# A change to a kernel

A Trainium2 kernel in raw Bass. Each change is traced through the code before it is run; then its result is given, and at the end why.

## The inputs

From the reference program:

~~~python
D_MODEL = 1024
BATCH = 1
SEQ = 1024
DEPTH = 1
CHUNK = 64
N_MIXERS = 3
N_HEADS = 16
HEAD_DIM = D_MODEL // N_HEADS
Q_BLOCK = 128
SG_CHUNK = 128
SG_WIDTH = D_MODEL
SG_GROUPS = 8
SG_GROUP_DIM = SG_WIDTH // SG_GROUPS
CONV_WIDTH = 31
D_FF = 4 * D_MODEL
N_A = (DEPTH + 2) // N_MIXERS
N_B = (DEPTH + 1) // N_MIXERS
N_C = DEPTH // N_MIXERS
EPS = 1e-6
D_MIX = D_MODEL
D_POOL = D_MIX // 4
POOL_WINDOWS = (2, 4, 8, 16)
N_POOL_GROUPS = len(POOL_WINDOWS)
POOL_GROUP = D_POOL // N_POOL_GROUPS
D_RWKV = D_MIX - D_POOL
HEAD_SIZE = 64
N_RWKV_HEADS = D_RWKV // HEAD_SIZE
D_DECAY_LORA = 64
D_AAA_LORA = 64
D_GATE_LORA = 128
D_RWKV_IN = 3 * D_RWKV + D_DECAY_LORA + D_AAA_LORA + D_GATE_LORA
D_IN = D_POOL + D_RWKV_IN
N_GROUPS = 4
EXPERTS_PER_GROUP = 8
N_EXPERTS = N_GROUPS * EXPERTS_PER_GROUP
TOP_K = 2
D_EXPERT = D_MODEL // 4
ROW_BLOCK = 128
LN_EPS = 1e-5
LNX_EPS = 64e-5
DEEPNORM_ALPHA = (2.0 * DEPTH) ** 0.25
DEEPNORM_BETA = (8.0 * DEPTH) ** -0.25
def setup_inputs(seed=0):
    out = dict(first_inputs(seed))
    for name, value in second_inputs(seed + 1).items():
        if name != "x":
            out[name + "_2"] = value
    return out
def setup_inputs(seed=0):
    import zlib
    import numpy as np
    out = dict(_drawn_inputs(seed))
    spreads = {}
    factors = {'norm_mix': 4.219,
     'fox_q_norm': 5.695,
     'fox_k_norm': 6.257,
     'a0_2': 4.622,
     'k_k_2': 23.644,
     'k_a_2': 3.193,
     'lnx_b_2': 28.92,
     'ln1_b_2': 3.768,
     'router_group_b_2': 4.998,
     'router_expert_b_2': 7.635,
     'ln2_b_2': 5.52,
     'w_up_2': 4.148,
     'lnx_g_2': 3.401}
    for name, (base, spread) in spreads.items():
        noise = np.random.default_rng([zlib.crc32(name.encode()), seed]).standard_normal(out[name].shape)
        drawn = base * np.exp(spread * noise) if base else spread * noise
        out[name] = __import__('jax').numpy.asarray(drawn.astype(out[name].dtype))
    for name, factor in factors.items():
        out[name] = (out[name] * factor).astype(out[name].dtype)
    return out
~~~

## The kernel

This version passes the check below. Parts that the changes do not touch are left out, as marked.

~~~python
from contextlib import ExitStack
import concourse.bass as bass
from concourse import mybir
F32 = mybir.dt.float32
BF16 = mybir.dt.bfloat16
I32 = mybir.dt.int32
U32 = mybir.dt.uint32
ALU = mybir.AluOpType
ACT = mybir.ActivationFunctionType
AX = mybir.AxisListType
P = 128
S = 1024
D = 1024
TT = S // P
# ... lines 15 to 18 left out
QKV = 3 * D
# ... lines 20 to 23 left out
    def __init__(self, nc, tag):
        self.nc, self.tag, self.stack = nc, tag, ExitStack()
# ... lines 26 to 30 left out
    def sb(self, name, shape, dt=F32):
        return self.stack.enter_context(self.nc.sbuf_tensor(f"{self.tag}_{name}", shape, dt))
    def ps(self, name, shape, dt=F32):
        return self.stack.enter_context(self.nc.psum_tensor(f"{self.tag}_{name}", shape, dt))
    def sem(self, name):
        handle = self.stack.enter_context(self.nc.semaphore(f"{self.tag}_{name}"))
        USED.append(handle)
        return handle
# ... lines 39 to 53 left out
    ident = scope.sb("ident", [P, P])
    ones = scope.sb("ones", [P, P])
    cumul = scope.sb("cumul", [P, P])
# ... lines 57 to 80 left out
        last = nc.tensor.matmul(pmod[:, m:m + 1], lhsT=acc[m // KT][:, (m % KT) * P:(m % KT + 1) * P],
                                rhs=ones[:, 0:1], start=True, stop=True)
# ... lines 83 to 100 left out
        acc = main[:, 0:2, 2 * D:3 * D]
        cols_in = s.sem("cols_in")
        x_in = [s.sem("x_in0"), s.sem("x_in1")]
# ... lines 104 to 209 left out
def stage_qkv(nc, hT, wf, fb, wf_in, w_qkv, qk_gain, main, sums, ss, f_rows, gates, norm, gain):
    CHUNKS = QKV // QN
# ... lines 212 to 223 left out
        ps = s.ps("ps", [P, 8, NB])
# ... lines 225 to 231 left out
        gain_in, mm, taken, part, squared, summed = (s.sem(n) for n in "gain_in mm taken part squared summed".split())
# ... lines 233 to 237 left out
        steps = [(c, i, name) for c in range(CHUNKS) for i in range(4) for name in order(i)]
# ... lines 239 to 362 left out
                def gather(c, i):
                    dve.wait_ge(taken, 4 * c + i + 1)
                    add(c, i, "c11", block_of(c, i, "c11"), "m2", first_copy)
                    add(c, i, "u2", u2, "m6", first_copy)
                    dve.wait_ge(part, part_at(c, i, "u2"))
                    if c < NORMED:
                        reduce_squares(c, i, "c11")
                    add(c, i, "u3", u3, "m7", u2)
                    add(c, i, "u4", u2, "m5", u2)
                    dve.wait_ge(part, part_at(c, i, "u3"))
                    add(c, i, "c22", block_of(c, i, "c22"), "m5", u3)
                    add(c, i, "c21", block_of(c, i, "c21"), "m4", u3)
                    if c < NORMED:
                        reduce_squares(c, i, "c22")
                        reduce_squares(c, i, "c21")
                    dve.wait_ge(part, part_at(c, i, "u4"))
                    add(c, i, "c12", block_of(c, i, "c12"), "m3", u2)
                    if c < NORMED:
                        reduce_squares(c, i, "c12")
                    dve.wait_ge(part, part_at(c, i, "c12"))
# ... lines 383 to 448 left out
    def __init__(self):
        self.at = {}
# ... lines 451 to 459 left out
        p, pos = g // TT, g % TT
# ... lines 461 to 476 left out
def stage_attention(nc, x, xres, qkv, norm, gain, tail, f_rows, w_ada, w_o, silu, ada_acc, ident, ident16, future16):
    first = attention_turns()
    with Scope(nc, "att") as s:
# ... lines 480 to 505 left out
        with nc.Block() as block:
# ... lines 507 to 530 left out
            def _(pe):
# ... lines 532 to 540 left out
                def scores(g):
# ... lines 542 to 544 left out
                    for c in range(parts_of(g)):
# ... lines 546 to 550 left out
                        for h in range(2):
                            hp = slice(h * HD, (h + 1) * HD)
                            ins = nc.tensor.matmul(score[:, 2 * (m % 2) + h, 0:n * P].rearrange("p (a b) -> p a b", b=P),
# ... lines 554 to 572 left out
                def with_v(g):
                    p, pos, i = g // TT, g % TT, tile_of(g)
# ... lines 575 to 596 left out
                for g in range(STEPS):
                    p, pos = g // TT, g % TT
# ... lines 599 to 614 left out
            def _(dve):
# ... lines 616 to 641 left out
                def out_rows(p, half):
# ... lines 643 to 661 left out
                for g in range(STEPS):
                    p, pos = g // TT, g % TT
# ... lines 664 to 682 left out
            def _(act):
# ... lines 684 to 702 left out
                def exps(g, h):
                    p, pos, i = g // TT, g % TT, tile_of(g)
# ... lines 705 to 713 left out
                for g in range(STEPS):
                    p, pos = g // TT, g % TT
# ... lines 716 to 752 left out
def finish_pass(nc, dve, C, gate, xres, t1, ended, base, copied):
    m1, m5, m6, m7, m2, m4, m3 = (C[:, i, :] for i in range(7))
    done = [0]
# ... lines 756 to 759 left out
    def row(c, t, n, from_step):
        cs = slice(n * NB, (n + 1) * NB)
        dve.wait_ge(ended, from_step)
        scaled = step(nc.vector.tensor_tensor(c, c, gate[:, cs], ALU.mult))
# ... lines 764 to 793 left out
def stage_out_mlp(nc, main, tail, early, w1, w2, w_head, xres, ada_acc, b_ada, cols, modc, gates, ones, ident):
# ... lines 795 to 799 left out
    with Scope(nc, "mlp") as s:
# ... lines 801 to 805 left out
        ps = s.ps("ps", [P, 8, NB])
# ... lines 807 to 823 left out
        mm, gated, added = s.sem("mm"), s.sem("gated"), s.sem("added")
        sq_done, var_ok, root, rstd_ok, xn_done, turned, h_taken = (
            s.sem(n) for n in "sq_done var_ok root rstd_ok xn_done turned h_taken".split())
        x_turned, x_taken, head_in = s.sem("x_turned"), s.sem("x_taken"), s.sem("head_in")
        w1_in = [s.sem(f"w1_in{n}") for n in range(2)]
        w2_in = [s.sem(f"w2_in{n}") for n in range(4)]
        up, down, taken, part, squared = s.sem("up"), s.sem("down"), s.sem("taken"), s.sem("part"), s.sem("squared")
# ... lines 831 to 854 left out
        def slot(j):
# ... lines 856 to 870 left out
        with nc.Block() as block:
# ... lines 872 to 912 left out
            def _(pe):
# ... lines 914 to 989 left out
                def down_product(g, j, name):
# ... lines 991 to 995 left out
                    T, S = down_sum[j % 2][0:3], down_sum[j % 2][3]
# ... lines 997 to 1118 left out
            def _(dve):
                def sums_of(n):
                    A11, A12, A21, A22 = (w1s[:, n % 2, k0:k0 + HK, f * P:(f + 1) * P]
                                          for f, k0 in ((0, 0), (0, HK), (1, 0), (1, HK)))
                    S = [sums[n % 2][:, i, :].rearrange("p (k f) -> p k f", k=HK) for i in range(4)]
# ... lines 1124 to 1156 left out
                def gather(n, j):
                    dve.wait_ge(taken, n + 1)
                    add(n, "u2", u2, "m6", first_copy)
                    dve.wait_ge(part, part_at(n, "u2"))
                    add(n, "u3", u3, "m7", u2)
                    add(n, "u4", u4, "m5", u2)
                    dve.wait_ge(part, part_at(n, "u3"))
                    add(n, "c22", c22, "m5", u3)
                    square(n, 2 * j + 1, QB, c22, "c22")
                    add(n, "c11", corner, "m2", first_copy)
                    square(n, 2 * j, 0, corner, "c11")
                    dve.wait_ge(squared, square_at(n, "c11"))
                    add(n, "c21", corner, "m4", u3)
                    square(n, 2 * j + 1, 0, corner, "c21")
                    dve.wait_ge(squared, square_at(n, "c21"))
                    add(n, "c12", corner, "m3", u4)
                    square(n, 2 * j, QB, corner, "c12")
                    dve.wait_ge(squared, square_at(n, "c12"))
                def down_sums(g, j, i, x):
                    at = FPAIRS * g + j
                    T, S = down_sum[j % 2][0:3], down_sum[j % 2][3]
# ... lines 1178 to 1291 left out
class Steps:
    def __init__(self, sem, names):
        self.sem, self.names = sem, names.split()
    def at(self, i, name):
        return i * len(self.names) + self.names.index(name) + 1
class Early:
    def __init__(self, scope, par_all):
        self.par_all = par_all
        self.ws = scope.sb("ws", [P, 3, KT, P])
        self.up = scope.sb("up", [P, 3, P])
        self.gains = scope.sb("gains", [P, PAIRS * P])
        self.cst = scope.sb("cst", [P, 4 + LEVELS + 1, WIN])
        self.head_of = scope.sb("head_of", [P, 2])
        self.keep = scope.sb("keep", [P, 2 * P])
def stage_pool(nc, main, tail, early, head_cols, pool_w, inv_count, lora_in, gate, xres, y_dram, ident, pre, A):
    PAD = 16
    LORA, POOLED = (3, 2), (1, 0)
    GROUP_ORDER = LORA + POOLED
    with Scope(nc, "pool") as s:
# ... lines 1311 to 1314 left out
        ps = s.ps("ps", [P, 8, NB])
        ws = early.rearrange("p (n k c) -> p n k c", n=4, k=KT)
# ... lines 1317 to 1319 left out
        acc = main[:, 6:8, 0:PAD + S]
# ... lines 1321 to 1323 left out
        mm, copied, cleared, ended = s.sem("mm"), s.sem("copied"), s.sem("cleared"), s.sem("ended")
        x_turned, x_taken, v, mapped, pooled, scaled, lora, bent = (
            s.sem(n) for n in "x_turned x_taken vector_step mapped pooled scaled lora bent".split())
        def place(half, n):
# ... lines 1328 to 1414 left out
                def done(ins):
                    step[0] += 1
                    ins.then_inc(v, 1)
                    dve.wait_ge(v, step[0])
# ... lines 1419 to 1460 left out
def stage_rwkv(nc, ps, main, tail, early, pre, w_rkv, lora_up, ln_rows, lora_in, w_mix, ident):
    UT = 2 * P
    UNITS = PAIRS * WPAIRS
    NW = UT // WIN
# ... lines 1465 to 1467 left out
    with Scope(nc, "rwkv") as s:
        ws, up, par_all, gains, cst, head_of, keep = pre.ws, pre.up, pre.par_all, pre.gains, pre.cst, pre.head_of, pre.keep
        xT, mixT = main[:, :, 2 * D:3 * D], main[:, :, 0:D]
# ... lines 1471 to 1533 left out
        def rows(e):
# ... lines 1535 to 1544 left out
        def each_unit(eng, body, around_last=None):
# ... lines 1546 to 1553 left out
        with nc.Block() as block:
# ... lines 1555 to 1917 left out
            def _(dve):
                tt, ts, stt = nc.vector.tensor_tensor, nc.vector.tensor_scalar, nc.vector.scalar_tensor_tensor
# ... lines 1920 to 1926 left out
                def body(q, col, new_pair, prev, win, nxt):
# ... lines 1928 to 1943 left out
                    def get(steps, unit, name, exists):
                        if exists:
                            wait(dve, steps, unit, name)
# ... lines 1947 to 2066 left out
def layer_norm_steps(nc, dve, src, stats, mv, g_row, b_row, n, done, root_ready, rooted):
# ... lines 2068 to 2072 left out
    done(nc.vector.reciprocal(mv[:, 2:3], mv[:, 2:3]))
# ... lines 2074 to 2076 left out
GROUPS = 4
PER_GROUP = 8
EXPERTS = GROUPS * PER_GROUP
D_EXP = D // 4
LOGITS = GROUPS + EXPERTS
MAX_MORE = S // P - 1
OVERFLOW = 2 * S // P - 1
BLOCKS = EXPERTS + OVERFLOW
# ... lines 2085 to 2106 stand in the diff
        ei = s.sb("ei", [P, 2, TT])
# ... lines 2108 to 2133 stand in the diff
                sp.dma_start(wr[:], w_router).then_inc(c_in, 16)
                sp.dma_start(br[:], b_router.partition_broadcast(P)).then_inc(c_in, 16)
                sp.dma_start(cnt[:], counts_in.partition_broadcast(P)).then_inc(c_in, 16)
                for n in range(AHEAD):
                    sp.dma_start(gu[n], w_gu[n]).then_inc(g_in, 16)
                    sp.dma_start(dn[n], w_d[n]).then_inc(g_in, 16)
                for t in range(TT):
                    sp.wait_ge(h_ready, t + 1)
                    sp.dma_start(h_dram[t * P:(t + 1) * P, :], hres[:, t, :]).then_inc(h_out, 16)
                sp.wait_ge(h_out, 16 * TT)
                sp.wait_ge(g_in, 32 * AHEAD)
            @block.tensor
            def _(pe):
# ... lines 2147 to 2151 left out
                def turn(t):
                    pe.wait_ge(h_ready, t + 1)
                    if t:
                        pe.wait_ge(taken, 2 * t)
# ... lines 2156 to 2159 left out
                def logits(t):
                    pe.wait_ge(taken, 2 * t + 2)
# ... lines 2162 to 2167 left out
                def count(t):
# ... lines 2169 to 2172 left out
                    last = nc.tensor.matmul(out, lhsT=cumul[:], rhs=both[:, t, :], start=True, stop=(t == 0))
                    if t:
                        last = nc.tensor.matmul(out, lhsT=ones[:], rhs=sums[:, t, :], start=False, stop=True)
                    if t == TT - 1:
# ... lines 2177 to 2182 stand in the diff
                        pe.wait_ge(mm_taken, t - 1)
                    mix(t, 0, range(KT))
                    mix(t, 1, range(0, 4))
                    turn(t - 1)
                    mix(t, 1, range(4, KT)).then_inc(mm, 1)
# ... lines 2188 to 2204 stand in the diff
                    act.wait_ge(turned, t + 1)
                    if t >= 2:
                        act.wait_ge(logit, t - 1)
                    for c in range(2):
                        nc.scalar.copy(hT[:, t % 2, 4 * c:4 * c + 4, :],
                                       ps[:, 4 + c, :].rearrange("p (k t) -> p k t", k=4)).then_inc(taken, 1)
# ... lines 2211 to 2216 left out
                act.wait_ge(exp_in, 2)
                nc.scalar.activation(gx[:], gx[:], ACT.Exp).then_inc(exps, 1)
                nc.scalar.activation(soft[:, 0, :], soft[:, 0, :], ACT.Exp).then_inc(exps, 1)
                act.wait_ge(exps, 2)
# ... lines 2221 to 2226 stand in the diff
                tt, ts, stt, red, ttr = (nc.vector.tensor_tensor, nc.vector.tensor_scalar, nc.vector.scalar_tensor_tensor,
                                         nc.vector.tensor_reduce, nc.vector.tensor_tensor_reduce)
                def done(ins):
                    step[0] += 1
                    ins.then_inc(v, 1)
                    dve.wait_ge(v, step[0])
                def normalise(t):
                    b = 2 * (t % 2)
                    h = hres[:, t, :]
                    dve.wait_ge(mm, t + 1)
# ... lines 2237 to 2240 left out
                    dve.sem_inc(h_ready, 1)
# ... lines 2242 to 2246 left out
                iota_g, iota_e, iota_p = cnt[:, IG:IG + GROUPS], cnt[:, IE:IE + EXPERTS], cnt[:, IOTA:IOTA + P]
                limits = cnt[:, IJ:IJ + MAX_MORE]
                def route(t):
# ... lines 2250 to 2252 left out
                    gl, el = lg[:, t, 0:GROUPS], lg[:, t, GROUPS:]
                    first_max(gl, iota_g, g4[:, 0, :], top[:, t, 0:1], top[:, t, 3:4], g4[:, 1, :])
                    done(ts(gx[:, t, :], gl, top[:, t, 0:1], None, ALU.subtract))
                    by_group = em[:].rearrange("p (g e) -> p g e", g=GROUPS)
                    done(tt(by_group, el.rearrange("p (g e) -> p g e", g=GROUPS),
                            g4[:, 1, :].unsqueeze(2).to_broadcast([P, GROUPS, PER_GROUP]), ALU.mult))
                    done(ts(g4[:, 2, :], g4[:, 1, :], -1.0, FAR, ALU.add, ALU.mult))
                    done(tt(by_group, by_group, g4[:, 2, :].unsqueeze(2).to_broadcast([P, GROUPS, PER_GROUP]), ALU.add))
                    first_max(em[:], iota_e, e32[:], top[:, t, 1:2], ei[:, 0, t:t + 1], oh[:, 0, t, :])
                    done(stt(out=em[:], in0=oh[:, 0, t, :], scalar=-3.0 * FAR, in1=em[:], op0=ALU.mult, op1=ALU.add))
# ... lines 2263 to 2268 stand in the diff
                    for c in range(2):
# ... lines 2270 to 2281 stand in the diff
                done(nc.vector.memset(row[:, 2, :], 1.0))
                for t in range(TT):
                    normalise(t)
# ... lines 2285 to 2287 left out
                        route(t - 1)
                    if t >= 2:
                        find_slot(t - 2)
# ... lines 2291 to 2297 stand in the diff
                done(red(row[:, 1, :], more[:], AX.X, ALU.add))
# ... lines 2299 to 2307 stand in the diff
                done(tt(blk[:, 0], blk[:, 0], turns[:], ALU.add))
                done(tt(blk[:, 0], blk[:, 0], ei[:], ALU.subtract))
# ... lines 2310 to 2336 stand in the diff
        idx = s.sb("idx", [P, NW], I32)
        xT = s.sb("xT", [P, 2, KT, P])
        sil = s.sb("sil", [P, 2, D_EXP])
        hid = s.sb("hid", [P, 2, D_EXP])
        hT = s.sb("hT", [P, 2, 2, P])
        y = s.sb("y", [P, 2, D])
# ... lines 2343 to 2348 stand in the diff
        class Ring:
            pass
        pipe, more = Ring(), Ring()
        for ring, tag in ((pipe, "p"), (more, "o")):
# ... lines 2353 to 2359 stand in the diff
        r_in, g_in = s.sem("r_in"), [s.sem(f"g_in{n}") for n in range(RING)]
        weighed, scaled, summed, added, centre, squared, rooted, inverse, shifted, ready, stored = (s.sem(n) for n in (
# ... lines 2362 to 2367 stand in the diff
            def _(sp):
                def load(b, n):
                    sp.dma_start(gu[n], w_gu[b]).then_inc(w_in[n], 16)
                    sp.dma_start(dn[n], w_d[b]).then_inc(w_in[n], 16)
# ... lines 2372 to 2375 left out
                for n in range(2):
                    sp.dma_start(rows[:, n, :], ln_rows[n].partition_broadcast(P)).then_inc(r_in, 16)
                for n in range(2):
                    sp.sem_inc(w_in[n], 32)
                    sp.wait_ge(x_in[n], 16)
# ... lines 2381 to 2391 left out
                with sp.Fori(0, OVERFLOW) as b:
                    with sp.If(b < n_over):
                        e = sp.value_load(over[0:1, bass.ds(b, 1)], min_val=0, max_val=EXPERTS - 1)
                        sp.wait_ge(more.downed, b + 1)
                        sp.dma_start(gu[0], w_gu[e]).then_inc(o_w_in, 16)
                        sp.dma_start(dn[0], w_d[e]).then_inc(o_w_in, 16)
# ... lines 2398 to 2401 left out
                        sp.sem_inc(o_stored, 1)
                for t in range(TT):
                    sp.wait_ge(ready, t + 1)
                    sp.dma_start(out_rows[t * P:(t + 1) * P, :], hres[:, t, :]).then_inc(stored, 16)
                sp.wait_ge(stored, 16 * TT)
            @block.gpsimd
# ... lines 2408 to 2420 stand in the diff
                        pool.sem_inc(gate, 1)
                        gather(NW * j + n, n, bass.ds(NW * j + n, 1))
                pool.wait_ge(pipe.x_turned, EXPERTS)
                n_over = number_of_overflow(pool)
# ... lines 2425 to 2430 stand in the diff
                        pool.sem_inc(gate, 1)
                        nc.gpsimd.indirect_dma_start(out=xg[:, 0, :], out_offset=None, in_=h_dram,
                                                     in_offset=bass.IndirectOffsetOnAxis(ap=idx[:, 0:1], axis=0)
                                                     ).then_inc(o_x_in, 16)
                        pool.wait_ge(o_y_out, 16 * b + 16)
                        pool.sem_inc(gate, 1)
                for n in range(2):
                    pool.wait_ge(y_out[n], 16 * (EXPERTS // 2 + 1))
                pool.sem_inc(gate, 1)
                for t in range(TT):
                    if t >= RING:
                        pool.wait_ge(summed, t - RING + 1)
                    for c in range(2):
                        nc.gpsimd.indirect_dma_start(out=yg[:, t % RING, c, :], out_offset=None, in_=y_dram,
                                                     in_offset=bass.IndirectOffsetOnAxis(ap=dest[:, c, t:t + 1], axis=0)
                                                     ).then_inc(g_in[t % RING], 16)
            @block.tensor
            def _(pe):
# ... lines 2449 to 2468 left out
                def p_turn_x(b, n, turn):
                    pe.wait_ge(x_in[n], 16 * turn)
                    pe.wait_ge(pipe.x_taken, b + 1)
                    turn_x(pipe, b, n)
                def p_up(b, n, turn):
                    pe.wait_ge(w_in[n], 32 * turn)
                    pe.wait_ge(pipe.x_taken, b + 2)
# ... lines 2476 to 2495 left out
                pe.sem_inc(pipe.gated, 2)
                pe.sem_inc(pipe.h_turned, 2)
                pe.sem_inc(pipe.downed, 2)
                pe.sem_inc(more.downed, 1)
                pe.sem_inc(more.x_turned, 1)
# ... lines 2501 to 2510 left out
                for b in range(EXPERTS - NW, EXPERTS):
                    if b + 1 < EXPERTS:
                        p_up(b + 1, (b + 1) % NW, EXPERTS // NW)
                    p_turn_h(b, b % NW)
# ... lines 2515 to 2526 stand in the diff
                        up(more, b, 0)
                        pe.wait_ge(more.hidden, b + 1)
                        turn_h(more, b, 0)
                        pe.wait_ge(more.h_taken, b + 1)
                        down(more, b, 0)
                pe.wait_ge(weighed, 2 * TT)
                for t in range(TT):
                    weigh_rows(t)
            @block.scalar
            def _(act):
                def take_x(ring, b, n):
                    nc.scalar.copy(xT[:, n % 2, :, :].rearrange("p a b -> p (a b)"),
                                   px[:].rearrange("p a b -> p (a b)")).then_inc(ring.x_taken, 1)
# ... lines 2540 to 2555 left out
                act.sem_inc(pipe.x_taken, 1)
                act.sem_inc(pipe.y_taken_a, 1)
# ... lines 2558 to 2592 left out
            def _(dve):
# ... lines 2594 to 2613 left out
                def finish(t):
                    dve.wait_ge(rooted, t + 1)
                    nc.vector.reciprocal(mv[:, t, 3:4], mv[:, t, 3:4]).then_inc(inverse, 1)
                    dve.wait_ge(inverse, t + 1)
# ... lines 2618 to 2623 stand in the diff
                nc.vector.memset(eps[:], LN_EPS).then_inc(scaled, 1)
                for t in range(TT):
                    nc.vector.tensor_scalar(hres[:, t, :], hres[:, t, :], ALPHA, None, ALU.mult).then_inc(scaled, 1)
                dve.sem_inc(pipe.hidden, 2)
                dve.sem_inc(pipe.h_taken, 2)
                dve.sem_inc(pipe.y_taken_v, 1)
                dve.sem_inc(y_out[0], 16)
                dve.sem_inc(y_out[1], 16)
                dve.sem_inc(o_stored, 1)
# ... lines 2633 to 2638 left out
                        p_take_y(b, n, 2 * j + n // 2 + 1)
                for b in range(EXPERTS - NW, EXPERTS):
                    if b + 1 < EXPERTS:
# ... lines 2642 to 2647 stand in the diff
                    with dve.If(b < n_over):
                        dve.wait_ge(more.silu, b + 1)
                        hidden(more, b, 0)
# ... lines 2651 to 2657 left out
                for t in range(TT):
                    dve.wait_ge(summed, t + 1)
                    nc.vector.tensor_tensor_reduce(out=hres[:, t, :], in0=ps[:, 2 * (t % RING):2 * (t % RING) + 2, :].rearrange("p a b -> p (a b)"),
# ... lines 2661 to 2665 left out
                    if t >= 2:
                        dve.wait_ge(ready, t - 1)
# ... lines 2668 to 2672 left out
                dve.wait_ge(ready, TT)
def first_program(nc, A, scope, xres, f_rows, consts):
    ident, ones, cumul, ident16, future16 = consts
    main = scope.sb("main", [P, TT, QKV])
    gates = scope.sb("gates", [P, 2, D])
# ... lines 2678 to 2691 left out
    early = scope.sb("early", [P, 8 * NB])
    stage_out_mlp(nc, main, tail, early[:], A["w1"], A["w2"], A["w_head"], xres, ada_acc, A["b_ada"], cols, modc, gates, ones, ident)
    return main, tail, early[:], gates, norm[:]
def second_program(nc, A, scope, main, tail, early, gates, norm, xres, h_dram, y_dram, out_rows, consts):
    ident, ones, cumul = consts[:3]
    with Scope(nc, "mixing") as x:
        with Scope(nc, "pre") as p:
            pre = Early(p, norm.rearrange("p t h -> p (t h)")[:, 0:PAIRS * WPAIRS * NPAR])
            stage_pool(nc, main, tail, early, A["head_cols"], A["pool_w"], A["inv_count"], gates, gates[:, 1, :], xres, y_dram, ident, pre, A)
            ps = x.ps("ps", [P, 8, NB])
            stage_rwkv(nc, ps, main, tail, early, pre, A["w_rkv"], A["lora_up"], A["ln1"], gates, A["w_mix"], ident)
        dest = scope.sb("dest", [P, 2, TT], I32)
# ... lines 2704 to 2717 stand in the diff
    k, m = w.shape
    return w.reshape(k // P, P, m // n, n).transpose(2, 1, 0, 3)
def layouts_second(np, I):
# ... lines 2721 to 2724 left out
    head = np.concatenate([pool, rw[:, 3 * dr:]], axis=1)
# ... lines 2726 to 2757 left out
def layouts_third(np, I):
    gu = np.concatenate([I["exp_gate_2"][0], I["exp_up_2"][0]], axis=2)
    counts = np.concatenate([np.arange(GROUPS), np.arange(EXPERTS), np.arange(OVERFLOW), P * np.arange(1, MAX_MORE + 1),
# ... lines 2761 to 2785 left out
def kernel(**inputs):
# ... lines 2787 to 2789 left out
    I = {k: np.asarray(v) for k, v in inputs.items()}
    L = {**layouts_first(np, I), **layouts_second(np, I), **layouts_third(np, I)}
    nc = _bacc.Bacc("TRN2", target_bir_lowering=False, num_devices=1)
    arrays, A = {}, {}
    for name, a in L.items():
        a = np.ascontiguousarray(a)
        arrays[f"in_{name}"] = a
        A[name] = nc.dram_tensor(f"in_{name}", a.shape, mybir.dt.from_np(a.dtype), kind="ExternalInput").ap()
    out = nc.dram_tensor("out_0", (1, S, D), F32, kind="ExternalOutput").ap()
    h_rows = nc.dram_tensor("h_rows", (S, D), F32, kind="Internal").ap()
    f_rows = nc.dram_tensor("f_rows", (HEADS, S), F32, kind="Internal").ap()
    y_rows = nc.dram_tensor("y_rows", (ROWS, D), F32, kind="Internal").ap()
    USED.clear()
    with Scope(nc, "all") as g:
        consts = constants(nc, g)
        xres = g.sb("xres", [P, TT, D])
        main, tail, early, gates, norm = first_program(nc, A, g, xres, f_rows, consts)
# ... lines 2807 to 2810 left out
~~~

## The check

Each version is built for the chip and then run in the instruction-level simulator with its race detector on. The run must end, and the outputs must be finite and agree with the reference within bounds. A version can fail by a data race, a semaphore race, a deadlock, NaN or inf, wrong values, a read of memory that it has not written, or a refusal by the build. The simulator fills memory that was never written with NaN and refuses most reads of bytes that still belong to an earlier tile.

## Change 1, to the kernel above

~~~diff
--- before.py
+++ after.py
@@ -2085,22 +2085,34 @@
 ROWS = BLOCKS * P
 FAR = 1e30
 IOTA = GROUPS + EXPERTS + OVERFLOW + MAX_MORE
-def stage_mix_route(nc, ps, mixT, ws, rows, hres, h_dram, w_router, b_router, counts_in, dest, wgt, over, tok_of_row, w_gu, w_d, gu, dn,
+class Routing:
+    def __init__(self, scope):
+        self.cnt = scope.sb("cnt", [P, IOTA + P])
+        self.top = scope.sb("top", [P, TT, 4])
+        self.gx = scope.sb("gx", [P, TT, GROUPS])
+        self.soft = scope.sb("soft", [P, 4, TT])
+        self.tok = scope.sb("tok", [P, TT])
+        self.row = scope.sb("row", [P, 6, EXPERTS])
+        self.place = scope.sb("place", [P, 2, TT])
+        self.blk = scope.sb("blk", [P, 4, 2, TT])
+        self.in_more = scope.sb("in_more", [P, 2, TT, OVERFLOW])
+        self.ob = scope.sb("ob", [P, OVERFLOW + 1])
+        self.x_in = [scope.sem(f"x_in{n}") for n in range(4)]
+def stage_mix_route(nc, ps, mixT, ws, rows, hres, h_dram, w_router, b_router, counts_in, dest, tok_of_row, routing, xg, w_gu, w_d, gu, dn,
                     ones, cumul, ident):
     IG, IE, IB, IJ = 0, GROUPS, GROUPS + EXPERTS, GROUPS + EXPERTS + OVERFLOW
     AHEAD = 2
+    cnt, top, gx, soft, tok = routing.cnt, routing.top, routing.gx, routing.soft, routing.tok
+    row, place, blk, x_in = routing.row, routing.place, routing.blk, routing.x_in
     with Scope(nc, "mixr") as s:
         stats = s.sb("stats", [P, 2, 6])
         mv = s.sb("mv", [P, 3])
         hT = s.sb("hT", [P, 2, KT, P])
         wr = s.sb("wr", [P, KT, LOGITS])
         br = s.sb("br", [P, LOGITS])
-        cnt = s.sb("cnt", [P, IOTA + P])
         lg = s.sb("lg", [P, TT, LOGITS])
-        top = s.sb("top", [P, TT, 4])
         own = s.sb("own", [P, TT])
         g4 = s.sb("g4", [P, 3, GROUPS])
-        gx = s.sb("gx", [P, TT, GROUPS])
         em = s.sb("em", [P, EXPERTS])
         e32 = s.sb("e32", [P, EXPERTS])
         oh = s.sb("oh", [P, 2, TT, EXPERTS])
@@ -2108,26 +2120,23 @@
         both = s.sb("both", [P, TT, EXPERTS])
         sums = s.sb("sums", [P, TT + 1, EXPERTS])
         pos = s.sb("pos", [P, 2, TT])
-        past = s.sb("past", [P, 2, MAX_MORE])
+        past = s.sb("past", [P, 2, TT, MAX_MORE])
         turns = s.sb("turns", [P, 2, TT])
-        place = s.sb("place", [P, 2, TT])
-        slot = s.sb("slot", [P, 2, TT, P])
+        slot = s.sb("slot", [P, 2, 2, P])
+        toh = s.sb("toh", [P, 2, TT, EXPERTS])
         base = s.sb("base", [P, 2 * TT, EXPERTS])
-        blk = s.sb("blk", [P, 4, 2, TT])
-        in_blk = s.sb("in_blk", [P, 2 * TT, BLOCKS])
-        row = s.sb("row", [P, 6, EXPERTS])
         more = s.sb("more", [P, EXPERTS, MAX_MORE])
-        ble = s.sb("ble", [P, OVERFLOW, EXPERTS])
-        ob = s.sb("ob", [P, OVERFLOW + 1])
-        soft = s.sb("soft", [P, 4, TT])
         toki = s.sb("toki", [P, TT], I32)
-        tok = s.sb("tok", [P, TT])
         c_in, g_in = s.sem("c_in"), s.sem("g_in")
         mm, mm_taken, v, root_ready, rooted, h_ready, h_out = (s.sem(n) for n in
                                                                "mm mm_taken vector_step root_ready rooted h_ready h_out".split())
         turned, taken, logit, lg_taken, both_ready, counted, pos_taken, total = (
             s.sem(n) for n in "turned taken logit lg_taken both_ready counted pos_taken total".split())
-        exp_in, exps, blocked, found, ready, tok_ready = (s.sem(n) for n in "exp_in exps blocked found ready tok_ready".split())
+        exp_in, exps, slotted, found, ready, tok_ready = (s.sem(n) for n in "exp_in exps slotted found ready tok_ready".split())
+        rows_known, slotted_half = s.sem("rows_known"), s.sem("slotted_half")
+        acc = s.sb("acc", [P, EXPERTS])
+        def rows_at(t):
+            return ps[:, 4, 0:EXPERTS] if t >= TT - 2 else ps[:, 7, (TT + 1) * EXPERTS:(TT + 2) * EXPERTS]
         with nc.Block() as block:
             @block.sync
             def _(sp):
@@ -2177,6 +2186,14 @@
                         last = nc.tensor.matmul(ps[:, 7, TT * EXPERTS:(TT + 1) * EXPERTS], lhsT=ones[:], rhs=sums[:, TT, :],
                                                 start=True, stop=True)
                     last.then_inc(counted, 1)
+                def first_rows(t):
+                    pe.wait_ge(slotted, t + 1)
+                    if t >= TT - 2:
+                        pe.wait_ge(taken, 2 * TT)
+                    for c in range(2):
+                        last = nc.tensor.matmul(rows_at(t), lhsT=slot[:, c, t % 2, :], rhs=toh[:, c, t, :],
+                                                start=(c == 0 and t != TT - 1), stop=(c == 1 and t != TT - 2))
+                    last.then_inc(found, 1)
                 pe.sem_inc(mm, 1)
                 for t in range(1, TT):
                     if t >= 2:
@@ -2188,17 +2205,17 @@
                     if t == 1:
                         pe.wait_ge(c_in, 48)
                     logits(t - 1)
+                    if t >= 3:
+                        first_rows(t - 3)
                     if t >= 2:
                         count(t - 2)
                 turn(TT - 1)
                 logits(TT - 1)
+                first_rows(TT - 3)
                 count(TT - 2)
                 count(TT - 1)
-                pe.wait_ge(blocked, 1)
-                for n in range(2 * TT):
-                    last = nc.tensor.matmul(ps[:, 6, 0:BLOCKS], lhsT=slot[:, n // TT, n % TT, :], rhs=in_blk[:, n, :],
-                                            start=(n == 0), stop=(n == 2 * TT - 1))
-                last.then_inc(found, 1)
+                first_rows(TT - 2)
+                first_rows(TT - 1)
             @block.scalar
             def _(act):
                 def take(t):
@@ -2221,6 +2238,13 @@
             @block.gpsimd
             def _(pool):
                 nc.gpsimd.iota(toki[:], pattern=[[P, TT]], base=0, channel_multiplier=1).then_inc(tok_ready, 1)
+                pool.wait_ge(mm, TT)
+                pool.wait_ge(h_out, 16 * TT)
+                pool.wait_ge(rows_known, 1)
+                for n in range(len(x_in)):
+                    nc.gpsimd.indirect_dma_start(out=xg[:, n, :], out_offset=None, in_=h_dram,
+                                                 in_offset=bass.IndirectOffsetOnAxis(ap=tok_of_row[:, n:n + 1], axis=0)
+                                                 ).then_inc(x_in[n], 16)
             @block.vector
             def _(dve):
                 step = [0]
@@ -2263,6 +2287,7 @@
                     first_max(em[:], iota_e, e32[:], top[:, t, 2:3], ei[:, 1, t:t + 1], oh[:, 1, t, :])
                     done(tt(both[:, t, :], oh[:, 0, t, :], oh[:, 1, t, :], ALU.add))
                     tt(sums[:, t + 1, :], sums[:, t, :], both[:, t, :], ALU.add).then_inc(both_ready, 1)
+                    done(tt(toh[:, :, t, :], oh[:, :, t, :], tok[:, t:t + 1].unsqueeze(2).to_broadcast([P, 2, EXPERTS]), ALU.mult))
                 def find_slot(t):
                     dve.wait_ge(both_ready, TT if t == TT - 1 else t + 1)
                     dve.wait_ge(counted, t + 1)
@@ -2270,12 +2295,18 @@
                         ttr(out=e32[:], in0=oh[:, c, t, :], in1=ps[:, 7, t * EXPERTS:(t + 1) * EXPERTS], scale=1.0, scalar=-1.0,
                             op0=ALU.mult, op1=ALU.add, accum_out=pos[:, c, t:t + 1]).then_inc(pos_taken, 1)
                         dve.wait_ge(pos_taken, 2 * t + c + 1)
-                    done(tt(past[:], pos[:, :, t:t + 1].to_broadcast([P, 2, MAX_MORE]),
-                            limits.unsqueeze(1).to_broadcast([P, 2, MAX_MORE]), ALU.is_ge))
-                    done(red(turns[:, :, t], past[:], AX.X, ALU.add))
-                    done(stt(out=place[:, :, t], in0=turns[:, :, t], scalar=-float(P), in1=pos[:, :, t], op0=ALU.mult, op1=ALU.add))
+                    if t >= 2:
+                        dve.wait_ge(found, t - 1)
+                    if 0 < t < TT - 1:
+                        dve.wait_ge(found, t)
+                        if t == 1:
+                            done(nc.vector.tensor_copy(acc[:], rows_at(t - 1)))
+                        else:
+                            done(tt(acc[:], acc[:], rows_at(t - 1), ALU.add))
                     for c in range(2):
-                        done(ts(slot[:, c, t, :], iota_p, place[:, c, t:t + 1], tok[:, t:t + 1], ALU.is_equal, ALU.mult))
+                        ts(slot[:, c, t % 2, :], iota_p, pos[:, c, t:t + 1], None, ALU.is_equal).then_inc(slotted_half, 1)
+                    dve.wait_ge(slotted_half, 2 * t + 2)
+                    dve.sem_inc(slotted, 1)
                 dve.wait_ge(tok_ready, 1)
                 done(nc.vector.tensor_copy(tok[:], toki[:]))
                 done(nc.vector.memset(sums[:, 0, :], 0.0))
@@ -2291,7 +2322,10 @@
                 route(TT - 1)
                 tt(soft[:, 0, :], top[:, :, 2], top[:, :, 1], ALU.subtract).then_inc(exp_in, 2)
                 find_slot(TT - 2)
-                dve.wait_ge(counted, TT)
+                find_slot(TT - 1)
+                dve.wait_ge(found, TT)
+                done(tt(acc[:], acc[:], rows_at(TT - 1), ALU.add))
+                nc.vector.tensor_copy(tok_of_row[:, 0:EXPERTS], acc[:]).then_inc(rows_known, 1)
                 done(nc.vector.tensor_copy(row[:, 0, :], ps[:, 7, TT * EXPERTS:(TT + 1) * EXPERTS]))
                 done(tt(more[:], row[:, 0, :].unsqueeze(2).to_broadcast([P, EXPERTS, MAX_MORE]),
                         limits.unsqueeze(1).to_broadcast([P, EXPERTS, MAX_MORE]), ALU.is_gt))
@@ -2299,9 +2333,12 @@
                 done(nc.vector.tensor_tensor_scan(row[:, 3, :], row[:, 2, :], row[:, 1, :], 0.0, ALU.mult, ALU.add))
                 done(tt(row[:, 4, :], row[:, 3, :], row[:, 1, :], ALU.subtract))
                 done(ts(row[:, 5, :], row[:, 4, :], float(EXPERTS - 1), None, ALU.add))
-                find_slot(TT - 1)
                 def flat(a):
                     return a.rearrange("p c t -> p (c t)")
+                done(tt(past[:].rearrange("p c t m -> p (c t) m"), flat(pos[:]).unsqueeze(2).to_broadcast([P, 2 * TT, MAX_MORE]),
+                        limits.unsqueeze(1).to_broadcast([P, 2 * TT, MAX_MORE]), ALU.is_ge))
+                done(red(flat(turns[:]), past[:].rearrange("p c t m -> p (c t) m"), AX.X, ALU.add))
+                done(stt(out=place[:], in0=turns[:], scalar=-float(P), in1=pos[:], op0=ALU.mult, op1=ALU.add))
                 done(tt(base[:], oh[:].rearrange("p c t e -> p (c t) e"), row[:, 5, :].unsqueeze(1).to_broadcast([P, 2 * TT, EXPERTS]),
                         ALU.mult))
                 done(red(flat(blk[:, 0]), base[:], AX.X, ALU.add))
@@ -2310,27 +2347,13 @@
                 done(ts(blk[:, 1], turns[:], 0.5, None, ALU.is_gt))
                 done(tt(blk[:, 0], blk[:, 0], blk[:, 1], ALU.mult))
                 done(tt(blk[:, 2], blk[:, 0], ei[:], ALU.add))
-                tt(in_blk[:], flat(blk[:, 2]).unsqueeze(2).to_broadcast([P, 2 * TT, BLOCKS]),
-                   iota_p[:, 0:BLOCKS].unsqueeze(1).to_broadcast([P, 2 * TT, BLOCKS]), ALU.is_equal).then_inc(blocked, 1)
                 done(stt(out=blk[:, 3], in0=blk[:, 2], scalar=float(P), in1=place[:], op0=ALU.mult, op1=ALU.add))
                 nc.vector.tensor_copy(dest[:], blk[:, 3]).then_inc(ready, 1)
-                done(tt(ble[:], row[:, 3, :].unsqueeze(1).to_broadcast([P, OVERFLOW, EXPERTS]),
-                        cnt[:, IB:IB + OVERFLOW].unsqueeze(2).to_broadcast([P, OVERFLOW, EXPERTS]), ALU.is_le))
-                done(red(ob[:, 0:OVERFLOW], ble[:], AX.X, ALU.add))
-                done(ts(ob[:, 0:OVERFLOW], ob[:, 0:OVERFLOW], float(EXPERTS - 1), None, ALU.min))
-                done(nc.vector.tensor_copy(ob[:, OVERFLOW:], row[:, 3, EXPERTS - 1:]))
-                nc.vector.tensor_copy(over[:], ob[0:1, :]).then_inc(ready, 1)
+                dve.wait_ge(ready, 1)
+                dve.wait_ge(rows_known, 1)
                 dve.wait_ge(exps, 2)
-                done(red(soft[:, 1, :], gx[:], AX.X, ALU.add))
-                done(ts(soft[:, 2, :], soft[:, 0, :], 1.0, None, ALU.add))
-                done(tt(soft[:, 1, :], soft[:, 1, :], soft[:, 2, :], ALU.mult))
-                done(nc.vector.reciprocal(wgt[:, 0, :], soft[:, 1, :]))
-                tt(wgt[:, 1, :], wgt[:, 0, :], soft[:, 0, :], ALU.mult).then_inc(ready, 1)
-                dve.wait_ge(found, 1)
-                nc.vector.tensor_copy(tok_of_row[:], ps[:, 6, 0:BLOCKS]).then_inc(ready, 1)
-                dve.wait_ge(ready, 4)
-def stage_experts_combine(nc, h_dram, w_gu, w_d, gu, dn, xg, over, tok_of_row, y_dram, room, rows, diag, hres, dest, wgt, ln_rows, out_rows,
-                          ident):
+def stage_experts_combine(nc, h_dram, w_gu, w_d, gu, dn, xg, over, tok_of_row, routing, y_dram, room, rows, diag, hres, dest, wgt, ln_rows,
+                          out_rows, ident):
     NW = 4
     RING = 4
     with Scope(nc, "ex") as s:
@@ -2343,6 +2366,9 @@
         yg = room.rearrange("p (r c) d -> p r c d", c=2)
         mv = s.sb("mv", [P, TT, 4])
         eps = s.sb("eps", [P, 1])
+        place_of = s.sb("place_of", [P, 2 * TT, P])
+        ble = s.sb("ble", [P, OVERFLOW, EXPERTS])
+        cnt, row, blk, soft, gx, in_more, ob = (routing.cnt, routing.row, routing.blk, routing.soft, routing.gx, routing.in_more, routing.ob)
         ps = s.ps("ps", [P, 2 * RING, NB])
         px, pg, ph, py = (ps[:, 2 * n:2 * n + 2, :] for n in range(4))
         names = "x_turned x_taken gated silu hidden h_turned h_taken downed y_taken_a y_taken_v"
@@ -2353,7 +2379,9 @@
             (ring.x_turned, ring.x_taken, ring.gated, ring.silu, ring.hidden, ring.h_turned, ring.h_taken, ring.downed,
              ring.y_taken_a, ring.y_taken_v) = (s.sem(f"{tag}_{n}") for n in names.split())
         w_in = [s.sem(f"w_in{n}") for n in range(NW)]
-        x_in = [s.sem(f"x_in{n}") for n in range(NW)]
+        x_in = routing.x_in
+        placed, listed, o_found, o_rows, late, over_known = (s.sem(n) for n in (
+            "placed listed o_found o_rows late over_known".split()))
         y_out = [s.sem("y_out0"), s.sem("y_out1")]
         idx_ready, gate = s.sem("idx_ready"), s.sem("pool_gate")
         o_w_in, o_x_in, o_y_out, o_idx, o_stored = (s.sem(n) for n in "o_w_in o_x_in o_y_out o_idx o_stored".split())
@@ -2362,6 +2390,7 @@
             "weighed scaled summed added centre squared rooted inverse shifted ready stored".split()))
         y_rows = y_dram.rearrange("(b p) d -> b p d", p=P)
         def number_of_overflow(eng):
+            eng.wait_ge(over_known, 1)
             return eng.value_load(over[0:1, OVERFLOW:OVERFLOW + 1], min_val=0, max_val=OVERFLOW)
         with nc.Block() as block:
             @block.sync
@@ -2408,13 +2437,14 @@
             def _(pool):
                 def gather(b, n, index):
                     nc.gpsimd.tensor_copy(idx[:, n:n + 1], tok_of_row[:, index]).then_inc(idx_ready, 1)
-                    pool.wait_ge(idx_ready, b + 1)
+                    pool.wait_ge(idx_ready, b - NW + 1)
                     pool.sem_inc(gate, 1)
                     nc.gpsimd.indirect_dma_start(out=xg[:, n, :], out_offset=None, in_=h_dram,
                                                  in_offset=bass.IndirectOffsetOnAxis(ap=idx[:, n:n + 1], axis=0)
                                                  ).then_inc(x_in[n], 16)
-                for n in range(NW):
-                    gather(n, n, slice(n, n + 1))
+                for n in range(2 * TT):
+                    nc.gpsimd.tensor_scalar(place_of[:, n, :], cnt[:, IOTA:IOTA + P], routing.place[:, n // TT, n % TT:n % TT + 1], None,
+                                            ALU.is_equal).then_inc(placed, 1)
                 with pool.Fori(1, EXPERTS // NW) as j:
                     for n in range(NW):
                         pool.wait_ge(pipe.x_turned, NW * j + n - NW + 1)
@@ -2425,6 +2455,7 @@
                 with pool.Fori(0, OVERFLOW) as b:
                     with pool.If(b < n_over):
                         pool.wait_ge(more.x_turned, b + 1)
+                        pool.wait_ge(o_rows, 1)
                         pool.sem_inc(gate, 1)
                         nc.gpsimd.tensor_copy(idx[:, 0:1], tok_of_row[:, bass.ds(b + EXPERTS, 1)]).then_inc(o_idx, 1)
                         pool.wait_ge(o_idx, b + 1)
@@ -2515,12 +2546,20 @@
                     if b + 2 < EXPERTS:
                         p_turn_x(b + 2, (b + 2) % NW, EXPERTS // NW)
                     p_down(b, b % NW)
+                pe.wait_ge(pipe.x_taken, EXPERTS + 1)
+                pe.wait_ge(placed, 2 * TT)
+                pe.wait_ge(listed, 1)
+                for n in range(2 * TT):
+                    last = nc.tensor.matmul(px[:, 0, 0:OVERFLOW], lhsT=place_of[:, n, :], rhs=in_more[:, n // TT, n % TT, :],
+                                            start=(n == 0), stop=(n == 2 * TT - 1))
+                last.then_inc(o_found, 1)
                 pe.wait_ge(pipe.y_taken_a, EXPERTS + 1)
                 pe.wait_ge(pipe.y_taken_v, EXPERTS + 1)
                 n_over = number_of_overflow(pe)
                 with pe.Fori(0, OVERFLOW) as b:
                     with pe.If(b < n_over):
                         pe.wait_ge(o_x_in, 16 * b + 16)
+                        pe.wait_ge(o_rows, 1)
                         turn_x(more, b, 0)
                         pe.wait_ge(o_w_in, 32 * b + 32)
                         pe.wait_ge(more.x_taken, b + 1)
@@ -2618,6 +2657,31 @@
                     dve.wait_ge(shifted, t + 1)
                     nc.vector.scalar_tensor_tensor(out=hres[:, t, :], in0=y[:, t % 2, :], scalar=mv[:, t, 3:4], in1=rows[:, 1, :],
                                                    op0=ALU.mult, op1=ALU.add).then_inc(ready, 1)
+                steps = [0]
+                def done(ins):
+                    steps[0] += 1
+                    ins.then_inc(late, 1)
+                    dve.wait_ge(late, steps[0])
+                tt, ts, red = nc.vector.tensor_tensor, nc.vector.tensor_scalar, nc.vector.tensor_reduce
+                done(tt(ble[:], row[:, 3, :].unsqueeze(1).to_broadcast([P, OVERFLOW, EXPERTS]),
+                        cnt[:, GROUPS + EXPERTS:GROUPS + EXPERTS + OVERFLOW].unsqueeze(2).to_broadcast([P, OVERFLOW, EXPERTS]), ALU.is_le))
+                done(red(ob[:, 0:OVERFLOW], ble[:], AX.X, ALU.add))
+                done(ts(ob[:, 0:OVERFLOW], ob[:, 0:OVERFLOW], float(EXPERTS - 1), None, ALU.min))
+                done(nc.vector.tensor_copy(ob[:, OVERFLOW:], row[:, 3, EXPERTS - 1:]))
+                nc.vector.tensor_copy(over[:], ob[0:1, :]).then_inc(over_known, 1)
+                in_all = in_more[:].rearrange("p c t b -> p (c t) b")
+                done(tt(in_all, blk[:, 2].rearrange("p c t -> p (c t)").unsqueeze(2).to_broadcast([P, 2 * TT, OVERFLOW]),
+                        cnt[:, IOTA + EXPERTS:IOTA + BLOCKS].unsqueeze(1).to_broadcast([P, 2 * TT, OVERFLOW]), ALU.is_equal))
+                for c in range(2):
+                    last = tt(in_more[:, c], in_more[:, c], routing.tok[:].unsqueeze(2).to_broadcast([P, TT, OVERFLOW]), ALU.mult)
+                    if c == 0:
+                        done(last)
+                last.then_inc(listed, 1)
+                done(red(soft[:, 1, :], gx[:], AX.X, ALU.add))
+                done(ts(soft[:, 2, :], soft[:, 0, :], 1.0, None, ALU.add))
+                done(tt(soft[:, 1, :], soft[:, 1, :], soft[:, 2, :], ALU.mult))
+                done(nc.vector.reciprocal(wgt[:, 0, :], soft[:, 1, :]))
+                done(tt(wgt[:, 1, :], wgt[:, 0, :], soft[:, 0, :], ALU.mult))
                 for t in range(TT):
                     for c in range(2):
                         nc.vector.tensor_scalar(diag[:, c, t, :], ident[:], wgt[:, c, t:t + 1], None, ALU.mult).then_inc(weighed, 1)
@@ -2642,6 +2706,8 @@
                         p_hidden(b + 1, b + 1)
                     p_take_h(b, b)
                     p_take_y(b, b, b // 2 + 1)
+                dve.wait_ge(o_found, 1)
+                nc.vector.tensor_copy(tok_of_row[:, EXPERTS:BLOCKS], px[:, 0, 0:OVERFLOW]).then_inc(o_rows, 1)
                 dve.wait_ge(y_out[0], 16 * (EXPERTS // 2 + 1))
                 n_over = number_of_overflow(dve)
                 with dve.Fori(0, OVERFLOW) as b:
@@ -2704,14 +2770,15 @@
         wgt = scope.sb("wgt", [P, 2, TT])
         over = scope.sb("over", [1, OVERFLOW + 1], I32)
         tok_of_row = scope.sb("tok_of_row", [P, BLOCKS], I32)
+        routing = Routing(scope)
         own = early.rearrange("p (n f d) -> p n f d", n=2, f=2)
         gu = [main[:, :, c:c + NB] for c in (2 * D, 2 * D + NB, D, D + NB)]
         dn = [own[:, 0], own[:, 1], main[:, 0:2, 0:D], main[:, 2:4, 0:D]]
-        stage_mix_route(nc, ps, main[:, :, 0:D], main[:, :, D:2 * D], gates, xres, h_dram, A["w_router"], A["b_router"], A["counts"], dest, wgt,
-                        over, tok_of_row, A["w_gu"], A["w_d"], gu, dn, ones, cumul, ident)
+        stage_mix_route(nc, ps, main[:, :, 0:D], main[:, :, D:2 * D], gates, xres, h_dram, A["w_router"], A["b_router"], A["counts"], dest,
+                        tok_of_row, routing, main[:, 4:8, 0:D], A["w_gu"], A["w_d"], gu, dn, ones, cumul, ident)
     diag = tail[:, 0:2 * D].rearrange("p (c t n) -> p c t n", c=2, t=TT)
-    stage_experts_combine(nc, h_dram, A["w_gu"], A["w_d"], gu, dn, main[:, 4:8, 0:D], over, tok_of_row, y_dram, main[:, :, 2 * D:3 * D],
-                          gates, diag, xres, dest, wgt, A["ln2"], out_rows, ident)
+    stage_experts_combine(nc, h_dram, A["w_gu"], A["w_d"], gu, dn, main[:, 4:8, 0:D], over, tok_of_row, routing, y_dram,
+                          main[:, :, 2 * D:3 * D], gates, diag, xres, dest, wgt, A["ln2"], out_rows, ident)
 def col(v):
     return v.reshape(-1, P).T
 def chunks(w, n):
~~~

### Trace

1. The diff in order.
 - `Routing`: cnt, top, gx, soft, tok, row, place, blk, ob and four `x_in` semaphores move to the outer scope; in_more is new there.
 - Scratch in `mixr`: `slot` shrinks to [P,2,2,P], `toh` and `acc` are new, `past` gains a t axis. `slotted`, `slotted_half` and `rows_known` are new. `rows_at(t)` is bank 4 columns 0..31 for t = 6, 7, else bank 7 columns 288..319.
 - PE: `first_rows(t)` is threaded between `logits` and `count`; the final 16-matmul search is removed.
 - Pool: four indirect gathers into `main[:, 4:8, 0:D]`.
 - DVE: `toh` in `route`; the `acc` adds and `slot` double buffer in `find_slot`; `find_slot(7)` moves earlier; the overflow list and weights move out.
 - Experts stage: `place_of`, `ble`, `placed`, `listed`, `o_found`, `o_rows`, `late`, `over_known`; overflow rows are found through `px`.

2. Meaning of the new row table. `slot` is `iota_p == pos`, so positions 0..127 of an expert match and later ones match nothing. `toh` is one-hot times token. Their product summed over c and t gives the token at each row of each expert. `find_slot(1)` copies t=0, and `find_slot(2..6)` adds t=1..5. t=6 and t=7 share one bank 4 group, added after `found` 8. All eight tiles are counted once.

3. Accumulation flags. For t=0..5, c=0 starts and c=1 stops. For t=6, start is at c=0 with no stop; for t=7 there is no start and a stop at c=1. Could a start in bank 7 clear an open group? `count(t)` finishes its matmuls before the next `first_rows`, and each pair is issued together. The Trainium skill's PSUM page says that a start clears bits, not data, so finished results survive. Bank 4 has no other writer between t=6 and t=7 (`turn(7)` is earlier), so this closes.

4. Slot reuse and deadlock. `find_slot(t)` for t>=2 waits `found` t-1, meaning `first_rows(t-2)` has completed; the slot has parity t%2, so reuse is safe. The last trip, t=7, waits `found` 6, which `first_rows(5)` supplies. For 0<t<7 it also waits `found` t. PE issues `first_rows(t-1)` before `count(t)`, and `find_slot(t)` already needed `counted` t+1. At PE trip 3, `first_rows(0)` waits `slotted` 1 from DVE trip 2, whose `logits(1)` and `count(0)` stand in PE trip 2. There is no cycle.

5. Bank 7 in a middle trip. PE trip 5 issues `first_rows(2)`, then `count(3)`. The former waits `slotted` 3, which DVE raises after both `ttr` reads of bank 7, after the `acc` read of `rows_at(1)`, and after both slots. DVE next reads bank 7 in `find_slot(3)` after `counted` 4, which follows both PE writes. In the middle, writes and reads of bank 7 are fully separated, and the separator is the `slotted` wait in front of `count`.

6. Bank 7 at the end. PE order is `first_rows(5)`, `count(6)`, `count(7)`, `first_rows(6)`, `first_rows(7)`. No `first_rows` stands between `count(6)` and `count(7)`, so does `count(7)` wait for the DVE accumulator read?
 - DVE `find_slot(6)` waits `counted` 7, runs two `ttr` reads to `pos_taken` 14, then `found` 5 and 6 (already met by `first_rows(5)`), then runs `done(tt(acc[:], acc[:], rows_at(t - 1), ALU.add))`. `rows_at(5)` is bank 7, columns 288..319. Only then come the slots and `slotted` 7.
 - PE `count(7)` writes bank 7 columns 224..255 and then the total in columns 256..287.
 - Its leading lines 2169 to 2172 are left out but unchanged, so they cannot name the new `slotted`. `both_ready` 8 is raised by `route(7)`, before `find_slot(6)`. `pos_taken` 14 is raised before the accumulator read. `pos_taken` 15 belongs to `find_slot(7)`, which itself needs `counted` 8 from `count(7)`, so it cannot be the guard.
 - The printed signal that DVE raises between the `acc` read and `find_slot(7)`'s wait, other than its private `v`, is `slotted` (through `slotted_half`), and its first PE wait for 7 stands in `first_rows(6)`, after `count(7)`.
 So the DVE read and the PE writes have no printed ordering. Both become eligible at about `pos_taken` 14.

7. Do different columns excuse it? The PSUM page says that two engines on one bank and 32-partition quadrant collide even at disjoint columns, and that the chip does not arbitrate. Both accesses span 128 partitions, so every quadrant is shared. The same span avoids this for `first_rows(6)` by using bank 4 while `find_slot(7)` reads bank 7; the `acc` read in `find_slot(6)` is not so protected.

8. Bank 4 for t=6, 7. ACT reads banks 4 and 5 in `take`; `pe.wait_ge(taken, 2 * TT)` puts all those copies first. DVE reads bank 4 after `found` 8, with no later PE write in the block. Closed.

9. Early gathers. The destination rows 4..7 of `main[:, :, 0:D]` are the mix operand. Pool waits `mm` 8, raised by the last `mix(7, 1, ...)`, and the skill's TensorE page gives matmul completion in program order. `h_out` 128 makes the source complete and `rows_known` makes the int32 indices complete. Each gather has its own `x_in`, and the next stage waits 16. `idx_ready` counts from b=4: b-NW+1 is 1. Closed.

10. Experts stage. `place_of` is SBUF to SBUF on Pool, legal for that engine. The 16 px matmuls wait `x_taken` 33, `placed` 16 and `listed` 1; the DVE copy waits `o_found`, and the overflow `turn_x` waits `o_rows` before reusing px. `over` is guarded by `over_known` in every `number_of_overflow`. Pool's overflow index read waits `o_rows`. `wgt` is finished through `late` before `diag`. The new writes touch columns 32.. of `tok_of_row`, while the running gathers read columns below 32. These close.

11. Ranking. The one fault is step 6: during the last count, DVE reads bank 7 for `acc` while PE may write bank 7. It is met in the routing block, before any output. The values would otherwise be right and nothing stalls. The remaining doubt is the unprinted head of `count` and whether the detector reports this pair on disjoint columns. The forecast is a PSUM bank conflict between `count(7)` and the accumulator read in `find_slot(6)`.

Verdict before the run: it fails with a data race (chance of passing: 30 in 100).

### Result

The version failed with a data race.

~~~text
PsumBankConflict: PSUM bank conflict (core 0): DVE READ(mixing_ps) and the earlier PE WRITE(mixing_ps) both use PSUM bank 7, partitions 0-31, and nothing orders them: the earlier instruction is PE instruction #10764 and engine DVE is only synchronized with PE instructions through #10761.
Prior Instruction I-26297 :  PE Matmult out=[dt.float32@mixing_ps_set+3840:[[4096, 128], [1, 32]]] in=[dt.float32@mixr_sums_set+256:[[288, 128], [1, 32]], dt.float32@all_ones_set:[[128, 128], [1, 128]]] start_tensor_calc=True stop_tensor_calc=True tile_size=(128, 128) tile_position=(0, 0)  update:S[mixr_counted]++1
Current Instruction I-26970 : DVE TensorTensor wait:S[mixr_found]>=6 out=[dt.float32@mixr_acc_set:[[32, 128], [1, 32]]] in=[dt.float32@mixr_acc_set:[[32, 128], [1, 32]], dt.float32@mixing_ps_set+3872:[[4096, 128], [1, 32]]] op=AluOpType.add  update:S[mixr_vector_step]++1
~~~

## Trying a fix

Step 6 found it. The PE write at 3840, bank 7 column 256, is `count(7)`'s total; the DVE read at 3872 is `rows_at(5)`. `found` 6 covers only `first_rows(5)`. `count(7)` needs `slotted` 7. Similarly, without overflow, no printed wait orders `weigh_rows(0)` behind the DVE `px` copy.

~~~diff
--- before.py
+++ after.py
@@ -2214,4 +2214,5 @@
                 first_rows(TT - 3)
                 count(TT - 2)
+                pe.wait_ge(slotted, TT - 1)
                 count(TT - 1)
                 first_rows(TT - 2)
@@ -2570,4 +2571,5 @@
                         down(more, b, 0)
                 pe.wait_ge(weighed, 2 * TT)
+                pe.wait_ge(o_rows, 1)
                 for t in range(TT):
                     weigh_rows(t)
~~~

`slotted` 7 follows the completed `acc` read in `find_slot(6)`, which needs only `counted` 7 and `found` 6, both supplied before the new wait, so no cycle arises. `o_rows` is raised unconditionally after `o_found`, which PE has already issued. No space or count changes. The remaining risk is a later fault in the experts stage or in left-out lines, which the first stop hid. Chance of passing: 82 in 100.

The patched version passed the check.

The run confirms that `slotted` 7 removes the reported conflict; it does not prove the `o_rows` hunk, tested only with it. The patched version was not run on a chip.

The patch cures the fault. It gives up `count(7)` overlapping the `acc` read and slot writes of `find_slot(6)`. By the printed waits, placing `count(7)` after `first_rows(6)` would also do (not run).

"covers only": `found` 6 covers earlier PE work too. "needs only": `find_slot(6)` also needs `both_ready` 7.

## Why change 1 failed

The rule that decides is by PSUM bank and quadrant, not by address, and it stands in the Trainium skill's PSUM page. The page says that the hardware does not arbitrate and that colliding readers mostly get wrong data, so a chip is harmed when the two accesses overlap (not run).

Before the change, the printed routing lines read bank 7 only in the `ttr` and in the copy of the total after the last count. The left-out head of `count` likely waits on `pos_taken`, which covered the `ttr`.

The trace in hindsight. Steps 6 and 7 decided it, with the exact pair. The doubts about the head of `count` and about disjoint columns are settled: the detector found no order and reported the pair.

Step 10 is false in "the overflow `turn_x` waits `o_rows` before reusing px. These close." That wait stands inside `pe.If(b < n_over)`. With `n_over` 0, PE reaches `weigh_rows` after `y_taken_a` 33, `y_taken_v` 33, `over_known` 1 and `weighed` 16, all of which can be met before DVE makes its copy after the last expert. `ps[:, 0:2]` is both px and the pair of t=0. The body of `weigh_rows` is left out, so this second fault is likely, not shown: no run failed by it, and the patched version waits `o_rows` outside the branch. Step 11's "The one fault is step 6" rests on step 10 and goes too far for the same reason.

To carry over. When a new PSUM read is added to a handshake, check that it precedes the increment the writer waits on, by bank and quadrant, especially in the last trips where a pipelined wait no longer separates two writes; and check reuse of a bank on the path where a conditional block is skipped.
